# A change to a kernel

A Trainium2 kernel in raw Bass. Each change is traced through the code before it is run; then its result is given, and at the end why.

## The inputs

From the reference program:

~~~python
D_MODEL = 1024
BATCH = 1
SEQ = 512
DEPTH = 2
DEC_BATCH = 8
DEC_SEQ = 8
PAST_LEN = 1024
PAGE_SIZE = 128
N_A = DEPTH // 2
N_B = DEPTH - N_A
A_HEADS = 8
A_DK = 128
A_DV = 128
A_QK = A_HEADS * A_DK
A_VD = A_HEADS * A_DV
QKV_W = 2 * A_QK + A_VD
A_IN = QKV_W + A_VD + 2 * A_HEADS
A_CONV = 4
A_CHUNK = 64
B_HEADS = 8
B_DH = 64
B_VD = 2 * B_DH
B_QD = 2 * B_HEADS * B_DH
B_KVD = B_QD + B_HEADS * B_VD
ROPE_THETA = 10000.0
Q_BLOCK = 128
D_FF = 2816
F_CONV = 3
EPS = 1e-6
kernel_name = 'yoco_gdn_diffattn_convffn_step'
_drawn_inputs = setup_inputs
def setup_inputs(seed: int = 0) -> dict:
    key = jax.random.key(seed)
    ks = iter(jax.random.split(key, 40))
    f32 = jnp.float32
    def nrm(shape, scale):
        return jax.random.normal(next(ks), shape, f32) * scale
    def gain(shape):
        return 1.0 + nrm(shape, 0.02)
    n_pages = PAST_LEN // PAGE_SIZE
    n_used = DEC_BATCH * n_pages
    n_pool = n_used + max(n_used // 4, 1)
    page_table = jax.random.permutation(next(ks), n_pool)[:n_used].reshape(
        DEC_BATCH, n_pages).astype(jnp.int32)
    A = jax.random.uniform(next(ks), (N_A, A_HEADS), f32, 1.0, 16.0)
    dt = jnp.exp(jax.random.uniform(next(ks), (N_A, A_HEADS), f32, math.log(1e-3), math.log(1e-1)))
    return {
        'x_prompt': nrm((BATCH, SEQ, D_MODEL), 1.0),
        'x_sample': nrm((DEC_BATCH, DEC_SEQ, D_MODEL), 1.0),
        'state_delta': nrm((N_A, DEC_BATCH, A_HEADS, A_DK, A_DV), 0.1),
        'state_dconv': nrm((N_A, DEC_BATCH, A_CONV - 1, QKV_W), 1.0),
        'state_fconv': nrm((DEPTH, DEC_BATCH, F_CONV - 1, D_FF), 1.0),
        'cache_k': nrm((n_pool, PAGE_SIZE, 2 * B_HEADS, B_DH), 1.0),
        'cache_v': nrm((n_pool, PAGE_SIZE, B_HEADS, B_VD), 1.0),
        'page_table': page_table,
        'a_norm': gain((N_A, D_MODEL)),
        'a_w_in': nrm((N_A, D_MODEL, A_IN), D_MODEL ** -0.5),
        'a_conv_w': nrm((N_A, A_CONV, QKV_W), A_CONV ** -0.5),
        'a_A_log': jnp.log(A),
        'a_dt_bias': dt + jnp.log(-jnp.expm1(-dt)),
        'a_o_gain': gain((N_A, A_DV)),
        'a_w_out': nrm((N_A, A_VD, D_MODEL), A_VD ** -0.5),
        'kv_norm': gain((D_MODEL,)),
        'w_kv': nrm((D_MODEL, B_KVD), D_MODEL ** -0.5),
        'b_norm': gain((N_B, D_MODEL)),
        'b_w_q': nrm((N_B, D_MODEL, B_QD), D_MODEL ** -0.5),
        'b_lambda': nrm((N_B, 4, B_DH), 0.1),
        'b_subln': gain((N_B, B_VD)),
        'b_w_out': nrm((N_B, B_HEADS * B_VD, D_MODEL), (B_HEADS * B_VD) ** -0.5),
        'f_norm': gain((DEPTH, D_MODEL)),
        'f_w_up': nrm((DEPTH, D_MODEL, 2 * D_FF), D_MODEL ** -0.5),
        'f_conv_w': nrm((DEPTH, F_CONV, D_FF), F_CONV ** -0.5),
        'f_w_down': nrm((DEPTH, D_FF, D_MODEL), D_FF ** -0.5),
        'final_norm': gain((D_MODEL,)),
    }
def setup_inputs(seed=0):
    import zlib
    import numpy as np
    out = dict(_drawn_inputs(seed))
    spreads = {}
    factors = {'a_o_gain': 3.75, 'kv_norm': 2.85, 'b_norm': 5.566, 'b_subln': 6.295, 'final_norm': 2.79}
    for name, (base, spread) in spreads.items():
        noise = np.random.default_rng([zlib.crc32(name.encode()), seed]).standard_normal(out[name].shape)
        drawn = base * np.exp(spread * noise) if base else spread * noise
        out[name] = __import__('jax').numpy.asarray(drawn.astype(out[name].dtype))
    for name, factor in factors.items():
        out[name] = (out[name] * factor).astype(out[name].dtype)
    return out
~~~

## The kernel

This version passes the check below. Parts that the changes do not touch are left out, as marked.

~~~python
from contextlib import ExitStack
import concourse.bass as bass
from concourse import mybir
F32 = mybir.dt.float32
FR = mybir.dt.float32r
I32 = mybir.dt.int32
BF = mybir.dt.bfloat16
ALU = mybir.AluOpType
ACT = mybir.ActivationFunctionType
AX = mybir.AxisListType
P = 128
D = 1024
KB = D // P
SEQ = 512
NS = 8
TS = 8
ST = NS * TS
T = SEQ + ST
HALF = T // 2
TD = T + ST
NT = SEQ // P
H = 8
# ... lines 23 to 43 left out
FB, NB, FT = (0, 8, 16), (8, 8, 6), 2 * NF + 3 * KB
TB = (0, 24, 48)
DELTA_LINKS = 18
C_ID, C_ONE, C_PROMPT, C_SAMPLE = 0, 128, 256, 768
# ... lines 48 to 54 left out
C_END = 2706
O_BASE = 16512
O_HT = 0
# ... lines 58 to 60 left out
O_C = O_RB + T
O_SM = O_C + 2720
O_S = O_SM + 1100
O_NT = O_S + H * P
O_W = O_NT + 2 * KB * TD
O_R = O_W + 12288
END = 53144
def yoco_step(nc, io):
# ... lines 69 to 75 left out
    with ctx:
# ... lines 77 to 86 left out
        PS = ctx.enter_context(nc.psum_tensor("PS", [P, 8, 512], F32))
# ... lines 88 to 100 left out
        def at(off, *shape):
            n = size(shape)
            return shaped(place(off, n, F32), shape)
# ... lines 104 to 112 left out
        hT = at(O_HT, KB, T)
        xh, xl = at_r(O_NT, KB, TD), at_r(O_NT + KB * TD, KB, TD)
        xh_f, xl_f = as_f(O_NT, KB, TD), as_f(O_NT + KB * TD, KB, TD)
        acc, sq, rb = at(O_ACC, T), at(O_SQ, T), at(O_RB, T)
        C = at(O_C, C_END)
        ident, ones = C[:, C_ID:C_ID + P], C[:, C_ONE:C_ONE + P]
# ... lines 119 to 128 left out
        gT = small(KB, 6)
        hgT = small(2)
        eps = small(1)
# ... lines 132 to 148 left out
        NU = NT * H + 4
# ... lines 150 to 154 left out
        esum, nrm = small(3, NU), small(2 * NU)
# ... lines 156 to 167 left out
        class Slots:
            def __init__(self, off, n, cols, raw=None):
# ... lines 170 to 177 left out
                self.hi = [at_r(off + (n + 2 * i) * w, KB, cols) for i in range(n)]
                self.lo = [at_r(off + (n + 2 * i + 1) * w, KB, cols) for i in range(n)]
# ... lines 180 to 182 left out
        inW = Slots(O_W, 2, P)
        oq = O_W + 6 * KB * P
        qkvT = at(oq, NQ, T)
        oz = oq + NQ * T
        zT = at(oz, H, T)
        o = oz + H * T
        X = at(oq, NT + 1, D)
# ... lines 190 to 199 stand in the diff
        tailA = at(o + 4 * LA + NQ * RA, NQ, TA)
        rowsA = at(o + 4 * LA + NQ * (RA + TA), QKV)
        gB = at(O_NT, 16, 512)
        gA = at(O_NT + 16 * 512, 16, 512)
        assert O_NT + 32 * 512 == oq
        SS = at(O_NT, 4, 16, P)
        woutA = Slots(o, 2, P)
        vexp = at(oq, 4, 4, P)
# ... lines 208 to 210 left out
        zh, zh_f, zl = at_r(oq + 2 * H * T, H, T), as_f(oq + 2 * H * T, H, T), at_r(oz, H, T)
# ... lines 212 to 278 left out
        kv_split, w_hi, w_lo = sem("kv_split"), sem("w_hi"), sem("w_lo")
        xh_ready, xl_ready, dup = sem("xh_ready"), sem("xl_ready"), sem("dup")
        z_act, up_scl, kv_half = sem("z_act"), sem("up_scl"), sem("kv_half")
        cm_done, cm_evac = sem("cm_done"), sem("cm_evac")
        dve_ch, act_ch, pool_ch = sem("dve_ch"), sem("act_ch"), sem("pool_ch")
        eps_set, convA, siluA, tailA_done = sem("eps_set"), sem("convA"), sem("siluA"), sem("tailA_done")
        sq_ready, sq_used, ab_ev = sem("sq_ready"), sem("sq_used"), sem("ab_ev")
        ab_mm, ab_x, ab_exp, gates = sem("ab_mm"), sem("ab_x"), sem("ab_exp"), sem("gates")
# ... lines 287 to 299 left out
        b_masks, o_sqP, o_hi, o_loD, o_loP, o_samp = (sem(n) for n in (
# ... lines 301 to 315 left out
        B_IN, B_WO, B_DN = 0, [40, 56], [48, 64]
        M_WO = [40, 48]
        W_IN, W_WO, W_UP, W_KV = 0, [32, 120], [40, 128], 108
        X_A, X_Z, X_F, X_KV = 0, 8, [14, 30], 22
        def one_of(i, n=1):
            return slice(i * n, (i + 1) * n) if isinstance(i, int) else bass.ds(i * n, n)
# ... lines 322 to 325 left out
        def two(v):
            return v.rearrange("p (a b) -> p a b", a=2)
        def bc(v, n):
            return v.unsqueeze(2).to_broadcast([v.shape[0], v.shape[1], n])
# ... lines 330 to 336 left out
            def link(self, ins):
                self.n += 1
                ins.then_inc(self.s, 1)
                self.eng.wait_ge(self.s, self.off + self.n)
# ... lines 341 to 354 left out
        def turns(groups):
            if len(groups) == 1:
                return [(r, groups[0]) for r in range(1, ROUNDS + 1)]
            first, second = groups
# ... lines 359 to 374 left out
        def _(sp):
            with nc.allow_non_contiguous_dma(reason="small rows"):
                sp.dma_start(C[:, 0:C_PROMPT], consts[:, 0:C_PROMPT]).then_inc(ld_c, 16)
# ... lines 378 to 383 left out
                for n in range(2):
                    sp.dma_start(inW.raw[n], w_in[:, :, n * P:(n + 1) * P]).then_inc(ld_in[n], 16)
# ... lines 386 to 388 left out
                sp.dma_start(C[:, C_PROMPT:C_END], consts[:, C_PROMPT:C_END]).then_inc(ld_pt, 16)
# ... lines 390 to 397 left out
            def stream(w, slots, sems, iters, done, base, started=False):
                if not started:
                    first_two(w, slots, sems)
                with sp.Fori(1, iters) as i:
                    for n in range(2):
                        sp.wait_ge(done, base + 2 * i + (n - 1))
                        sp.dma_start(slots[n], w[:, :, bass.ds(2 * P * i + n * P, P)]).then_inc(sems[n], 16)
# ... lines 405 to 417 left out
            for m in range(4):
                if m >= 2:
                    sp.wait_ge(w_lo, W_WO[0] + m - 1)
# ... lines 421 to 429 left out
            for m in range(4, KB):
                sp.wait_ge(w_lo, W_WO[0] + m - 1)
                out_weights(m, woutS[m % 2])
            for m in range(6):
                if m < 2:
                    sp.wait_ge(w_lo, W_WO[0] + KB - 1 + m)
                else:
                    sp.wait_ge(cm_done, M_WO[0] - 1 + (m - 2) // 2)
                out_weights(m, woutS[m])
            for u in range(4):
                if u == 3:
                    sp.wait_ge(cm_done, M_WO[0] + 1)
# ... lines 442 to 447 left out
            sp.wait_ge(cm_done, M_WO[0] + 2)
            out_weights(7, woutS[1])
            def ffn(l):
                w = f_w_up[l].rearrange("(k p) n -> p k n", p=P)
                w_down = f_w_down[l].rearrange("(k p) n -> p k n", p=P)
                sp.wait_ge(cm_done, M_WO[l] + 1)
# ... lines 454 to 457 left out
                for p in range(3):
                    b0, nb = FB[p], NB[p]
                    with sp.Fori(0 if p else 1, nb // 2) as i:
                        for j in range(2):
                            for v in range(2):
                                sp.wait_ge(w_lo, 4 * i + (W_UP[l] + TB[p] + 2 * j + v - 3))
# ... lines 464 to 466 left out
                    with sp.Fori(0, 2) as i:
                        for m in range(4):
                            sp.wait_ge(w_lo, 4 * i + (W_UP[l] + TB[p] + 2 * nb + m - 3))
                            sp.dma_start(upW.raw[m][:, 0:nb, :], w_down[:, b0:b0 + nb, bass.ds(4 * P * i + m * P, P)]
                                         ).then_inc(ld_up[m], 16)
                if l == 0:
                    for n in range(2):
                        sp.wait_ge(w_lo, W_UP[0] + FT - 2 + 2 * n)
# ... lines 475 to 511 left out
            def page(cache, slot, landed, n, free=None, count=None):
# ... lines 513 to 515 left out
                sp.dma_start(slot, cache[bass.ds(idx, 1)].rearrange("a p h d -> p (a h d)")).then_inc(landed, 16)
# ... lines 517 to 564 left out
        def _(pe):
            def mm(out, lhsT, rhs, start=True, stop=True):
                return nc.tensor.matmul(out, lhsT, rhs, start=start, stop=stop)
            def tr(out, in_, n=P):
                return nc.tensor.transpose(out, in_, ident[0:n, 0:n])
            pe.wait_ge(ld_c, 16)
            for m in range(KB):
# ... lines 572 to 580 left out
                tr(PS[:, b + 1, 0:ST], X[0:ST, NT, m * P:(m + 1) * P], ST).then_inc(xt_done, 1)
                if m == 1:
# ... lines 583 to 585 left out
                    tr(PS[:, 0, 48:50], rowsH[0:2, 0:P], 2).then_inc(ct_done, 1)
# ... lines 587 to 590 left out
                for c in range(8 * (m - 5), 8 * (m - 4)):
                    last = tr(PS[:, 2 + 5 * (c // 12), RA * (c % 12):RA * (c % 12 + 1)], rowsI[0:RA, c * P:(c + 1) * P], RA)
            last.then_inc(ct_done, 1)
            def mm3(out, wh, wl, h, l, start, stop):
                mm(out, wh, h, start, False)
                mm(out, wh, l, False, False)
                return mm(out, wl, h, False, stop)
            def norm(n, bank, whole=True, tokens=None, col=0):
                pe.wait_ge(acc_ready, n + 1)
                for h in range(2 if whole else 0):
                    last = mm(PS[:, bank + h, 0:HALF], ones, acc[:, h * HALF:(h + 1) * HALF])
                if tokens is not None:
                    for t in range(NT):
                        mm(PS[:, tokens, col + t:col + t + 1], acc[:, t * P:(t + 1) * P], ones[:, 0:1])
                    e = slice(col + NT, col + NT + 1)
                    mm(PS[0:ST, tokens, e], acc[:, SEQ:T], ones[:, 0:1])
                    last = mm(PS[ST:P, tokens, e], acc[:, SEQ:T], ones[:, 0:1])
                last.then_inc(nrm_mm, 1)
            def channels3(n2, w, wbase, h, l, base, heads=False, first=0, sums=False):
                with pe.Fori(first, n2) as i:
                    for n in range(2):
                        pe.wait_ge(w_lo, 2 * i + (wbase + n + 1))
                        pe.wait_ge(cm_evac, base + 2 * i + (n + 1))
                        for f in range(2):
                            c = slice(f * HALF, (f + 1) * HALF)
                            if heads and n == 0 and f:
                                pe.wait_ge(o_samp, 1)
                            for k in range(KB):
                                if heads and n == 0 and f == 0:
                                    pe.wait_ge(o_loP if k % 2 else o_loD, k // 2 + 1)
                                last = mm3(PS[:, 2 * n + f, 0:HALF], w.hi[n][:, k, :], w.lo[n][:, k, :],
# ... lines 622 to 636 stand in the diff
                        pe.wait_ge(up_act, NF * l + 2 * i + (FB[p] + j + 1))
                        if entry and j:
                            pe.wait_ge(rb_ready, 2 + 2 * l)
                            pe.wait_ge(ct_evac, 3 + l)
                        for v in range(2):
                            n = 2 * j + v
                            if p:
                                pe.wait_ge(dn_ev, 16 * l + 8 * p + n + 1)
                            if entry and n < 2:
                                pe.wait_ge(cm_evac, B_WO[l] + 9 + n)
                            pe.wait_ge(w_lo, 4 * i + (W_UP[l] + TB[p] + n + 1))
                            for h in range(2):
                                c = slice(h * HALF, (h + 1) * HALF)
                                for k in range(KB):
                                    if entry and n == 0 and h == 0:
                                        pe.wait_ge(xl_ready, X_F[l] + k + 1)
                                    last = mm3(PS[:, 2 * n + h, 0:HALF], upW.hi[n][:, k, :], upW.lo[n][:, k, :],
# ... lines 654 to 661 left out
            def down(l, p):
# ... lines 663 to 670 left out
                with pe.Fori(0, 2) as i:
                    for n in range(4):
# ... lines 673 to 677 left out
                        else:
                            pe.wait_ge(cm_evac, 4 * i + (B_DN[l] + n - 1))
                        pe.wait_ge(w_lo, 4 * i + (W_UP[l] + TB[p] + 2 * nb + n + 1))
# ... lines 681 to 688 left out
            def in_tile(n, f, ks):
                c = slice(f * HALF, (f + 1) * HALF)
                for k in ks:
                    if n == 0 and f == 0:
                        pe.wait_ge(xl_ready, X_A + k + 1)
                    last = mm3(PS[:, 2 * n + f, 0:HALF], inW.hi[n][:, k, :], inW.lo[n][:, k, :],
                               xh[:, k, c], xl[:, k, c], k == 0, k == KB - 1)
                return last
            pe.wait_ge(w_lo, W_IN + 1)
# ... lines 698 to 700 left out
            last.then_inc(cm_done, 1)
            pe.wait_ge(w_lo, W_IN + 2)
            pe.wait_ge(ct_evac, 2)
            for f in range(2):
                last = in_tile(1, f, range(KB))
# ... lines 706 to 734 stand in the diff
                last = tr(PS[0:TA, 4 + b // 4, (b % 4) * P:(b % 4 + 1) * P], tailA[:, b, :])
            last.then_inc(tail_done, 1)
            channels3(16, inW, W_IN, xh, xl, B_IN, first=15)
            pe.wait_ge(tail_evac, 1)
            pe.wait_ge(cm_evac, B_IN + 31 + 2)
            for b in range(16, NQ):
                last = tr(PS[0:TA, 4 * (b // 4 - 4), (b % 4) * P:(b % 4 + 1) * P], tailA[:, b, :])
            last.then_inc(tr_done, 1)
            def turn_out(c, g, src, bank):
                pe.wait_ge(f_sc, 2 * c + g + 1)
                for u in range(4):
                    last = tr(PS[:, bank, u * P:(u + 1) * P], src[:, u, :])
                last.then_inc(f_tr, 1)
            def conv_turn(l):
                pe.wait_ge(ld_rf, 32 * (l + 1))
                for j in range(NF):
                    last = tr(PS[:, 6, RF * j:RF * (j + 1)], rowsE[0:RF, j * P:(j + 1) * P], RF)
                last.then_inc(ct_done, 1)
            def out_piece(n):
                m, k0 = n // 2, 4 * (n % 2)
                if k0 == 0:
                    pe.wait_ge(w_lo, W_WO[0] + m + 1)
                    pe.wait_ge(cm_evac, M_WO[0] - KB + m + 1)
# ... lines 758 to 760 left out
                if k0:
                    last.then_inc(cm_done, 1)
# ... lines 763 to 886 left out
            mm(PS[:, 7, 0:64], ones, gx16.rearrange("p a b -> p (a b)")).then_inc(s_dec, 1)
            delta((0,), NT, True, NT - 1)
            def state(n):
                u, c = n // 2, 2 * (n % 2)
                pe.wait_ge(s_vexp, u + 1)
                if n == 1:
                    pe.wait_ge(cm_evac, M_WO[0] + 2)
# ... lines 894 to 910 left out
            for m in range(KB):
                if m >= 4:
                    pe.wait_ge(cm_evac, B_WO[0] + m - 1)
# ... lines 914 to 917 left out
                last.then_inc(cm_done, 1)
# ... lines 919 to 942 left out
            def kv_steps(n, h, t):
                for j in range(KB // 2):
# ... lines 945 to 947 left out
                    hi, lo = kv_hi[h][:, j, :], kv_lo[h][:, j, :]
# ... lines 949 to 951 left out
            for n in range(6):
                for h in range(2):
                    pe.wait_ge(kv_split, 2 * n + h + 1)
                    for t in range(NT + 1):
                        if h == 0 and n == 0 and t in (0, 2, 4):
                            pe.wait_ge(cm_evac, B_DN[0] + 7 + t // 2)
# ... lines 958 to 1046 left out
            def d_turn_probs(s):
# ... lines 1048 to 1050 left out
                tr(PS[0:ST, 6, P:2 * P], Pd[:, PAST:PAST + ST]).then_inc(d_pt, 1)
# ... lines 1052 to 1068 left out
            def pair(p, s):
                first = s is None
# ... lines 1071 to 1092 left out
            def first_tile(n, f, ks):
                c = slice(f * HALF, (f + 1) * HALF)
                for k in ks:
                    if n == 0 and f == 0:
                        pe.wait_ge(o_loP if k % 2 else o_loD, k // 2 + 1)
# ... lines 1098 to 1102 left out
            mm(PS[:, K_BANK[1], :], ones, hsq).then_inc(hn_mm, 1)
            d_turn_probs(NS - 1)
            d_values(NS - 1, range(NPG + 1))
            pe.wait_ge(w_lo, W_WO[1] + 1)
            pe.wait_ge(cm_evac, B_WO[1] + 2)
# ... lines 1108 to 1111 left out
            mm(PS[:, 5, :], ones, sqs.rearrange("p a b -> p (a b)")).then_inc(hn_mm, 1)
            first_tile(0, 0, range(4, KB))
            pe.wait_ge(w_lo, W_WO[1] + 2)
            first_tile(1, 0, range(KB))
            pe.wait_ge(o_samp, 1)
            first_tile(0, 1, range(KB)).then_inc(cm_done, 1)
            first_tile(1, 1, range(KB)).then_inc(cm_done, 1)
# ... lines 1119 to 1134 left out
            pe.wait_ge(cm_evac, B_DN[1] + 8 + 2)
# ... lines 1136 to 1149 left out
        @block.vector
        def _(dve):
            V = nc.vector
            ch = Chain(dve, dve_ch)
            link = ch.link
            def copy(out, in_):
# ... lines 1156 to 1163 stand in the diff
            V.memset(padA[0][:, 0:CA - 1], 0.0).then_inc(convA, 1)
            V.memset(padA[1][:, 0:CA - 1], 0.0).then_inc(convA, 1)
            def low(k, base, n):
                dve.wait_ge(xh_ready, base + k + 1)
                if n is None:
                    tt(xl[:, k, 0:T], hT[:, k, :], xh_f[:, k, 0:T], ALU.subtract).then_inc(xl_ready, 1)
                else:
                    V.scalar_tensor_tensor(xl[:, k, 0:T], hT[:, k, :], gT[:, k, n:n + 1], xh_f[:, k, 0:T],
                                           ALU.mult, ALU.subtract).then_inc(xl_ready, 1)
            def double(base):
                dve.wait_ge(xl_ready, base + 8)
                copy(xl[:, :, T:TD], xl_f[:, :, SEQ:T]).then_inc(dup, 1)
            for m in range(KB):
                b = 3 + 2 * (m % 2)
                dve.wait_ge(xt_done, m + 1)
                copy(hT[:, m, :], PS[:, b:b + 2, :].rearrange("p a n -> p (a n)")[:, 0:T]).then_inc(h_ready, 1)
                if m == 1:
                    dve.wait_ge(ct_done, 1)
                    copy(gT.rearrange("p a b -> p (a b)"), PS[:, 0, 0:48]).then_inc(ct_evac, 1)
                    link(copy(hgT, PS[:, 0, 48:50]))
                    link(V.tensor_scalar(hgT[:, 1:2], hgT[:, 1:2], 1.0 - LAM_INIT, None, ALU.mult))
                    dve.wait_ge(ct_evac, 1)
                if m:
# ... lines 1187 to 1193 stand in the diff
                r = SEQ - HALF
                tt(pad[:, taps_:taps_ + HALF], PS[:, b, 0:HALF], rb[:, 0:HALF], ALU.mult)
                tt(pad[:, taps_ + HALF:taps_ + SEQ], PS[:, b + 1, 0:r], rb[:, HALF:SEQ], ALU.mult)
                return tt(pad[:, SEQ + taps_:SEQ + taps_ + NS * (taps_ + TS)].rearrange(
                    "p (s x) -> p s x", s=NS)[:, :, taps_:taps_ + TS],
                    PS[:, b + 1, r:HALF].rearrange("p (s x) -> p s x", s=NS),
                    rb[:, SEQ:T].rearrange("p (s x) -> p s x", s=NS), ALU.mult)
            def conv_pair(i):
                for n in range(2):
                    pad, cv, tp = padA[n], cvA[n], taps[n]
                    link(copy(tp, cstA[:, block_of(2 * i + n), :].rearrange("p a b -> p (a b)")))
                    dve.wait_ge(cm_done, 2 * i + (n + 1))
                    dve.wait_ge(convA, 2 * i + (n + 1))
                    dve.wait_ge(tailA_done, 2 * i + (n + 1))
                    pads(padA[n], 2 * n, CA - 1).then_inc(cm_evac, 1)
# ... lines 1209 to 1211 left out
                    dve.wait_ge(cm_evac, 2 * i + (n + 3))
# ... lines 1213 to 1219 left out
                            link(ins)
                        else:
                            ins.then_inc(convA, 1)
            dve.wait_ge(rb_ready, 1)
            conv_pair(0)
# ... lines 1225 to 1231 stand in the diff
            link(tt(sp1, sp1, bu(dtb, NT + 1), ALU.add))
            V.scalar_tensor_tensor(sp2, sp1, -1.0, sp1, ALU.mult, ALU.max).then_inc(ab_x, 1)
            dve.wait_ge(ab_exp, 1)
            link(V.tensor_scalar(beta, beta, 1.0, None, ALU.add))
            link(V.reciprocal(beta, beta))
# ... lines 1237 to 1239 left out
            for hh in range(2):
                r = slice(64 * hh, 64 * hh + 64)
# ... lines 1242 to 1249 left out
            with dve.Fori(2, NQ // 2) as i:
                ch.enter(10 * i + (-20))
                conv_pair(i)
                ch.leave(10, NQ // 2 - 2)
            link(V.tensor_reduce(seq4, C[:, C_SEQ16:C_SEQ16 + 16].rearrange("p (j i) -> p i j", j=4), AX.X, ALU.add))
# ... lines 1255 to 1262 stand in the diff
                for n in range(2):
                    dve.wait_ge(cm_done, NQ + 2 * i + (n + 1))
                    tt(two(zT[:, one_of(2 * i + n), :].rearrange("p a b -> p (a b)")), halves(2 * n),
                       two(rb), ALU.mult).then_inc(cm_evac, 1)
            with dve.Fori(0, 3) as i:
# ... lines 1268 to 1271 left out
            V.scalar_tensor_tensor(rowc, C[:, C_MAP + 1:C_MAP + 2], nlam, C[:, C_MAP:C_MAP + 1], ALU.mult,
                                   ALU.add).then_inc(lam_ok, 1)
            nP = NT * H
            by_w = nrm[:, 0:2 * nP].rearrange("p (t w h) -> p t w h", t=NT, w=2)
# ... lines 1276 to 1278 left out
            copy(scal[:, 4, nP:NU], nrm[:, 2 * nP + 4:2 * NU])
# ... lines 1280 to 1296 left out
            def out_early(m):
                dve.wait_ge(cm_done, M_WO[0] - KB + m + 1)
                tt(hT[:, m, 0:SPLIT], PS[:, 6 + m % 2, 0:SPLIT], hT[:, m, 0:SPLIT], ALU.add).then_inc(cm_evac, 1)
            def decay(u):
                dve.wait_ge(gpe[0], ROUNDS * NT + 7)
                tt(SS[:, u], SS[:, u], bc(egS[:, u, :], P), ALU.mult).then_inc(s_decay, 1)
# ... lines 1303 to 1430 left out
            def residual(base, xbase=None, n=None, done=None):
                for m in range(KB):
                    if done is None:
                        dve.wait_ge(cm_done, base + m + 1)
# ... lines 1435 to 1438 left out
                    tt(two(hT[:, m, :]), halves(banks), two(hT[:, m, :]), ALU.add).then_inc(cm_evac, 1)
# ... lines 1440 to 1445 left out
            for m in range(KB + 3):
                if m < KB:
                    dve.wait_ge(cm_done, M_WO[0] + m + 1)
                    tt(hT[:, m, SPLIT:T], PS[:, m % 4, 0:T - SPLIT], hT[:, m, SPLIT:T], ALU.add).then_inc(cm_evac, 1)
# ... lines 1450 to 1454 left out
            def gated(l, p, w, m):
                with dve.Fori(0, NB[p] // 2) as i:
                    ch.enter(8 * i)
                    for n in range(2):
# ... lines 1459 to 1483 left out
                        tt(av[n][:, SEQ:T].rearrange("p (s x) -> p s x", s=NS),
                           cv[:, SEQ + CF - 1:LF].rearrange("p (s x) -> p s x", s=NS)[:, :, 0:TS],
                           v1[:, r:HALF].rearrange("p (s x) -> p s x", s=NS), ALU.mult).then_inc(up_act, 1)
                        dve.wait_ge(act_hi, 2 * i + (blocks + 1))
                        blk = bass.ds(2 * i + n, 1)
                        tt(actL[:, blk, :].rearrange("p a b -> p (a b)"), av[n],
                           actH_f[:, blk, :].rearrange("p a b -> p (a b)"), ALU.subtract).then_inc(act_lo, 1)
                    ch.leave(8, NB[p] // 2)
            def ffn(l):
# ... lines 1493 to 1500 left out
                for p in range(3):
                    gated(l, p, w, m)
                    base = FT * l + TB[p] + 2 * NB[p]
                    if p < 2:
                        for c in range(KB):
                            dve.wait_ge(ft_done, base + c + 1)
                            tt(two(hT[:, c, :]), halves(2 * (c % 4)), two(hT[:, c, :]), ALU.add).then_inc(dn_ev, 1)
# ... lines 1508 to 1588 left out
            def d_out(s):
                dve.wait_ge(d_sel, s + 1)
                copy(OT[:, :, SEQ + TS * s:SEQ + TS * (s + 1)], PS[:, 6, ST:2 * ST].rearrange("p (q t) -> p q t", q=H)).then_inc(d_o, 1)
# ... lines 1592 to 1595 left out
            def pair(p, s):
                first = s is None
# ... lines 1598 to 1631 left out
            def head_low(m):
                dve.wait_ge(o_hi, m + 1)
                tt(ol[:, m, 0:SEQ], OT[:, m, 0:SEQ], oh_f[:, m, 0:SEQ], ALU.subtract).then_inc(o_loD, 1)
# ... lines 1635 to 1646 left out
            tt(ol[:, :, SEQ:T], ot_s, oh_f[:, :, SEQ:T], ALU.subtract).then_inc(o_samp, 1)
# ... lines 1648 to 1658 left out
        def _(act):
# ... lines 1660 to 1662 left out
            def f(out, in_, func, **kw):
                return A.activation(out, in_, func, **kw)
            def copy(out, in_):
                return A.activation(out, in_, ACT.Copy)
# ... lines 1667 to 1681 left out
            def high(k, n):
                if n is None:
                    copy(xh[:, k, 0:T], hT[:, k, :]).then_inc(xh_ready, 1)
                else:
                    A.activation(xh[:, k, 0:T], hT[:, k, :], ACT.Copy, scale=gT[:, k, n:n + 1]).then_inc(xh_ready, 1)
            def double(base):
                act.wait_ge(xh_ready, base + 8)
                copy(xh[:, :, T:TD], xh_f[:, :, SEQ:T]).then_inc(dup, 1)
            def weights(w, n):
                copy(w.hi2[n], w.raw2[n]).then_inc(w_hi, 1)
            with nc.allow_non_contiguous_dma(reason="small rows"):
# ... lines 1693 to 1697 left out
                act.dma_start(wab, a_w_in[0].rearrange("(k p) n -> p k n", p=P)[:, :, A_IN - 2 * H:A_IN]).then_inc(ld_sm, 16)
# ... lines 1699 to 1702 left out
            copy(tock, eps)
            act.wait_ge(ct_evac, 1)
            for k in range(KB):
                if k in (2, 3):
                    act.wait_ge(ld_in[k - 2], 16)
                    weights(inW, k - 2)
                act.wait_ge(h_ready, k + 1)
                high(k, 0)
                f(sqb[k], hT[:, k, :], ACT.Square).then_inc(sq_ready, 1)
            for n in range(2):
                act.wait_ge(cm_done, n + 1)
                act.wait_ge(ld_in[n], 32)
# ... lines 1715 to 1722 stand in the diff
                    act.wait_ge(ld_in[n], 16 * i + 32)
                    weights(inW, n)
                act.wait_ge(convA, 2 * i + (n + 3))
                blk = qkvT[:, block_of(2 * i + n), :].rearrange("p a b -> p (a b)")
                f(blk[:, 0:SEQ], cvA[n][:, 0:SEQ], ACT.Silu)
                f(blk[:, SEQ:T].rearrange("p (s x) -> p s x", s=NS),
                  cvA[n][:, SEQ + CA - 1:LA].rearrange("p (s x) -> p s x", s=NS)[:, :, 0:TS],
                  ACT.Silu).then_inc(siluA, 1)
                return blk
            def key_pair(i, refill=2):
                for n in range(2):
                    blk = silu_block(i, n, n >= 2 - refill)
                    act.wait_ge(siluA, 2 * i + (n + 3))
# ... lines 1736 to 1742 stand in the diff
            act.wait_ge(ld_pt, 16 * 5)
            link(f(beta, beta, ACT.Exp, scale=-1.0))
            link(f(sp2, sp2, ACT.Exp, scale=-1.0))
            link(f(alog, alog, ACT.Exp))
            act.wait_ge(cm_done, 5)
            act.wait_ge(ld_in[0], 16 * 4)
            weights(inW, 0)
            f(sp2, sp2, ACT.Ln, bias=one).then_inc(ab_exp, 1)
            key_pair(2, 1)
            with act.Fori(3, H) as i:
                key_pair(i)
# ... lines 1754 to 1765 stand in the diff
                    f(lame, lams, ACT.Exp).then_inc(lam_e, 1)
                if m < H - 2:
                    act.wait_ge(cm_done, NQ + m + 1)
                    act.wait_ge(ld_in[m % 2], 16 * (NQ // 2 + 1 + m // 2 + 1))
                    weights(inW, m % 2)
                act.wait_ge(cm_evac, NQ + m + 3)
                f(zT[:, m, :], zT[:, m, :], ACT.Silu).then_inc(z_act, 1)
            def out_sums(c, raws):
                for g, _ in raws:
                    act.wait_ge(gdv[g], len(R_DVE) * c + len(R_DVE))
                copy(tock, eps)
                for g, src in raws:
                    for u in range(4):
                        last = f(junk[g][:, u * P:(u + 1) * P], src[:, u, :], ACT.Square, accum_out=ssq[:, 4 * g + u:4 * g + u + 1])
# ... lines 1780 to 1789 left out
            def early_weights(m):
                if m >= 2:
                    act.wait_ge(cm_done, M_WO[0] - KB + m - 1)
# ... lines 1793 to 1880 left out
            def out_product(l, w, wfree):
                if l == 0:
                    act.wait_ge(s_out, 16 * 9)
                for m in range(KB):
                    if l and m < KB - 2:
                        act.wait_ge(cm_done, M_WO[l] + m + 1)
                        act.wait_ge(ld_wo[m % 2], PER_WO * l + 16 * (m // 2 + 2))
                        weights(w, m % 2)
                    act.wait_ge(cm_evac, B_WO[l] + m + 3)
# ... lines 1890 to 1895 left out
            def ffn(l):
# ... lines 1897 to 1903 left out
                for p in range(3):
# ... lines 1905 to 1915 left out
                    for m in range(KB if p < 2 else 4):
                        refill(m // 4, m % 4, TB[p] + 2 * NB[p])
                        if l == 0 and p == 2 and m:
                            act.wait_ge(cm_evac, B_DN[l] + m + 2)
                            high(m - 1, None)
                if l == 0:
                    for m in range(3, KB):
                        act.wait_ge(cm_evac, B_DN[l] + m + 3)
# ... lines 1924 to 1936 left out
            def turned(r):
# ... lines 1938 to 1944 left out
                elif r < 10:
                    copy(KTn[:, 4 * c:4 * c + 4, :], src[:, :, 0:ST]).then_inc(kt_ev, 1)
                else:
                    f(QT[:, 4 * c:4 * c + 4, SEQ:T], src[:, :, 0:ST], ACT.Copy, scale=0.125).then_inc(kt_ev, 1)
# ... lines 1949 to 1992 left out
            def d_exp(s):
                act.wait_ge(d_mx, s + 1)
                f(Pd, d_scores, ACT.Exp, bias=dnm, accum_out=dl).then_inc(d_ex, 1)
            def d_pe_copy(s):
                act.wait_ge(d_pt, s + 1)
                copy(PTd[:, 4:8, :].rearrange("p a b -> p (a b)"), PS[:, 5, :])
                copy(PTd[0:ST, 8, :], PS[0:ST, 6, P:2 * P]).then_inc(d_pe, 1)
            def head_log(m, src, dst):
# ... lines 2001 to 2003 left out
                f(dst, src, ACT.Ln, bias=eps, scale=1.0 / P).then_inc(hn_ln, 1)
# ... lines 2005 to 2007 left out
            def pair(p, s):
                first = s is None
# ... lines 2010 to 2052 left out
            f(sqs.rearrange("p a b -> p (a b)"), PS[:, 5, :], ACT.Ln, bias=eps, scale=1.0 / P).then_inc(hn_ln, 1)
# ... lines 2054 to 2064 left out
        def _(pool):
# ... lines 2066 to 2068 left out
            def copy(out, in_):
                return G_.tensor_copy(out, in_)
# ... lines 2071 to 2074 left out
            def low(w, n, idx):
                pool.wait_ge(w_hi, idx + 1)
                G_.tensor_tensor(w.lo2[n], w.raw2[n], w.hi_f[n], ALU.subtract).then_inc(w_lo, 1)
            def square_sum(m, evac, cols):
                pool.wait_ge(cm_evac, evac)
                link(mul(sq[:, cols], hT[:, m, cols], hT[:, m, cols]))
                link(G_.tensor_tensor(acc[:, cols], acc[:, cols], sq[:, cols], ALU.add))
            def out_product(l, w):
                for m in range(KB):
                    if m < KB - 2:
                        low(w, m % 2, W_WO[l] + m + 2)
                    pool.wait_ge(cm_evac, B_WO[l] + m + 3)
# ... lines 2087 to 2095 left out
            for m in range(KB):
                if m in (2, 3):
                    low(inW, m - 2, W_IN + m - 2)
                pool.wait_ge(sq_ready, m + 1)
                G_.tensor_tensor(acc, acc, sqb[m], ALU.add).then_inc(sq_used, 1)
                pool.wait_ge(sq_used, m + 1)
            pool.sem_inc(acc_ready, 1)
            with pool.Fori(0, NQ // 2) as i:
                ch.enter(2 * i)
                for n in range(2):
                    pool.wait_ge(w_hi, 2 * i + (n + 3))
                    G_.tensor_tensor(inW.lo2[n], inW.raw2[n], inW.hi_f[n], ALU.subtract).then_inc(w_lo, 1)
                    pool.wait_ge(cm_evac, 2 * i + (n + 3))
# ... lines 2109 to 2117 left out
            def stage(groups, it, sample):
                first = C_SAMPLE if sample else C_PROMPT
                upper = C[:, first:first + P]
                for g in groups:
# ... lines 2122 to 2128 left out
                    mul(u4(G[:, GX, :]), bu(upper, 4), bc(gateS if sample else gst[g], P)).then_inc(stgP[g], 1)
# ... lines 2130 to 2186 left out
            pool.wait_ge(cm_evac, B_IN + 34)
# ... lines 2188 to 2191 left out
            mul(gx16, bc(gateS, 16), bu(seq16, 4)).then_inc(s_gx, 1)
# ... lines 2193 to 2200 left out
            for u in range(4):
                v = gA[:, VN, u * P:(u + 1) * P]
                mul(vexp[:, u], bu(v, 4), bc(seq4, P)).then_inc(s_vexp, 1)
# ... lines 2204 to 2210 left out
            def ffn(l):
# ... lines 2212 to 2214 left out
                def refill(i, n, t):
                    pool.wait_ge(w_hi, 4 * i + (W_UP[l] + t + n + 5))
                    G_.tensor_tensor(upW.lo2[n], upW.raw2[n], upW.hi_f[n], ALU.subtract).then_inc(w_lo, 1)
# ... lines 2218 to 2245 left out
            pool.sem_inc(w_lo, 12)
            pool.wait_ge(rb_ready, 3)
            copy(ident_b, ident).then_inc(b_masks, 1)
            copy(causal_b, C[:, C_CAUSAL:C_CAUSAL + P]).then_inc(b_masks, 1)
            copy(new_b, C[:, C_NEW:C_NEW + NS * ST]).then_inc(b_masks, 1)
# ... lines 2251 to 2277 left out
            for m in range(1, H, 2):
                pool.wait_ge(o_hi, m + 1)
                G_.tensor_tensor(ol[:, m, 0:SEQ], OT[:, m, 0:SEQ], oh_f[:, m, 0:SEQ], ALU.subtract).then_inc(o_loP, 1)
# ... lines 2281 to 2336 left out
~~~

## The check

Each version is built for the chip and then run in the instruction-level simulator with its race detector on. The run must end, and the outputs must be finite and agree with the reference within bounds. A version can fail by a data race, a semaphore race, a deadlock, NaN or inf, wrong values, a read of memory that it has not written, or a refusal by the build. The simulator fills memory that was never written with NaN and refuses most reads of bytes that still belong to an earlier tile.

## Change 1, to the kernel above

~~~diff
--- before.py
+++ after.py
@@ -190,10 +190,11 @@
         rowsG = at(oq + (NT + 1) * D, D)
         rowsH = at(oq + (NT + 2) * D, P)
         rowsI = at(oq + 6400, QKV)
-        wab, wabg = at(oq + 9600, KB, 16), at(oq + 9728, KB, 16)
-        abT = at(oq + 6400, TD)
+        wab, wabg = at(oq + 9600, KB, 16), at(oq + 9728, KB, 32)
+        abT = at(oq + 6400, 256)
         sqb, sqn = [zT[:, k, :] for k in range(KB)], [sq, acc]
-        sqh = [at(O_S + n * P, P) for n in range(2)]
+        sqh = [at(O_S + n * ST, ST) for n in range(2)]
+        onehot, sumT = at(O_S + 640, 64), at(O_S + 704, 256)
         padA = [at(o + n * LA, LA) for n in range(2)]
         cvA = [at(o + 2 * LA + n * LA, LA) for n in range(2)]
         cstA = at(o + 4 * LA, NQ, RA)
@@ -622,15 +623,15 @@
                                            h[:, k, c], l[:, k, c], k == 0, k == KB - 1)
                         last.then_inc(cm_done, 1)
                         if sums:
-                            norm_sums(i + (-1), n)
-            def norm_sums(i, n):
+                            norm_sums(i + (-1), n, sums == "first")
+            def norm_sums(i, n, first=False, last=False):
+                def row(r):
+                    return onehot[:, bass.ds(32 - r, 32)] if not isinstance(i, int) else onehot[:, 32 - r:64 - r]
                 pe.wait_ge(sq_ready, 2 * i + (KB + n + 1))
                 for t in range(NT):
-                    mm(PS[:, 4, bass.ds(2 * i + (16 * t + n), 1)] if not isinstance(i, int) else
-                       PS[:, 4, 16 * t + 2 * i + n:16 * t + 2 * i + n + 1], sqn[n][:, t * P:(t + 1) * P], ones[:, 0:1])
-                mm(PS[:, 6, one_of(i)],
-                   sqh[n], ones[:, 0:1], n == 0, n == 1
-                   ).then_inc(sq_used, 1)
+                    mm(PS[32 * t:32 * t + 32, 4, 0:P], row(2 * i + n), sqn[n][:, t * P:(t + 1) * P],
+                       first and n == 0, last and n == 1)
+                mm(PS[0:32, 6 - n, 0:ST], row(i), sqh[n], first, last).then_inc(sq_used, 1)
             def up(l, p):
                 def pair(i, entry):
                     for j in range(2):
@@ -706,29 +707,32 @@
             last.then_inc(cm_done, 1)
             norm(0, 4, True, 5, 400)
             pe.wait_ge(ab_x, 1)
-            for h in range(2):
-                for k in range(KB):
-                    last = mm(PS[0:16, 6 + h, 0:HALF], wabg[:, k, :], hT[:, k, h * HALF:(h + 1) * HALF],
-                              k == 0, k == KB - 1)
+            for k in range(KB):
+                for t in range(NT):
+                    mm(PS[32 * t:32 * t + 32, 7, 0:P], wabg[:, k, :], hT[:, k, t * P:(t + 1) * P], k == 0, k == KB - 1)
+                last = mm(PS[0:32, 6, 0:ST], wabg[:, k, :], hT[:, k, SEQ:T], k == 0, k == KB - 1)
             last.then_inc(ab_mm, 1)
-            channels3(2, inW, W_IN, xh, xl, B_IN, first=1, sums=True)
+            channels3(2, inW, W_IN, xh, xl, B_IN, first=1, sums="first")
             pe.wait_ge(ab_ev, 1)
-            for t in range(NT + 1):
-                last = tr(PS[:, 7, 16 * t:16 * t + 16], abT[0:16, t * P:(t + 1) * P], 16)
-            last.then_inc(ab_mm, 1)
+            tr(PS[:, 7, 0:P], abT[:, 0:P])
+            tr(PS[:, 7, P:P + 32], abT[0:32, P:2 * P], 32).then_inc(ab_mm, 1)
             pe.wait_ge(ld_pt, 16 * 5)
             channels3(H, inW, W_IN, xh, xl, B_IN, first=2, sums=True)
             channels3(H + 1, inW, W_IN, xh, xl, B_IN, first=H)
             for n in range(2):
-                norm_sums(H - 1, n)
+                norm_sums(H - 1, n, last=True)
             pe.wait_ge(gates, 1)
             for c, tri, end in ((0, C_PROMPT, ones), (NT * H, C_SAMPLE, C[:, C_SAME:C_SAME + P])):
                 v = gateS if c else gate[:, 0:NT, :].rearrange("p a h -> p (a h)")
                 n = 4 if c else NT * H
-                mm(PS[:, 5, c:c + n], C[:, tri:tri + P], v)
-                last = mm(PS[:, 5, NU + c:NU + c + n], end, v)
+                mm(PS[:, 7, c:c + n], C[:, tri:tri + P], v)
+                last = mm(PS[:, 7, NU + c:NU + c + n], end, v)
             last.then_inc(ab_mm, 1)
-            channels3(15, inW, W_IN, xh, xl, B_IN, first=H + 1)
+            channels3(14, inW, W_IN, xh, xl, B_IN, first=H + 1)
+            pe.wait_ge(ab_ev, 2)
+            tr(PS[:, 4, 0:P], sumT[:, 0:P])
+            tr(PS[:, 4, P:P + 32], sumT[0:32, P:2 * P], 32).then_inc(ab_mm, 1)
+            channels3(15, inW, W_IN, xh, xl, B_IN, first=14)
             pe.wait_ge(tailA_done, 24 + 2)
             pe.wait_ge(ab_exp, 2)
             for b in range(16):
@@ -1156,8 +1160,10 @@
                 return V.tensor_copy(out, in_)
             def tt(out, a, b, op):
                 return V.tensor_tensor(out, a, b, op)
-            V.memset(sqh[0], 0.0)
-            V.memset(sqh[1], 0.0)
+            V.memset(onehot[:, 0:32], 0.0)
+            V.memset(onehot[:, 33:64], 0.0)
+            V.memset(onehot[:, 32:33], 1.0)
+            V.memset(wabg[:, :, 16:32], 0.0)
             V.memset(eps, EPS).then_inc(eps_set, 1)
             V.memset(zero, 0.0)
             V.memset(one, 1.0).then_inc(eps_set, 1)
@@ -1187,7 +1193,7 @@
                     low(m - 1, X_A, 0)
             low(KB - 1, X_A, 0)
             dve.wait_ge(ld_sm, 16)
-            tt(wabg, wab, bc(gT[:, :, 0], 16), ALU.mult).then_inc(ab_x, 1)
+            tt(wabg[:, :, 0:16], wab, bc(gT[:, :, 0], 16), ALU.mult).then_inc(ab_x, 1)
             dve.wait_ge(ct_done, 2)
             copy(cstA[:, :, :].rearrange("p (a b) c -> p a (b c)", a=2), PS[:, 2:8:5, 0:12 * RA]).then_inc(ct_evac, 1)
             def pads(pad, b, taps_):
@@ -1225,7 +1231,7 @@
             conv_pair(1)
             dve.wait_ge(ld_pt, 16 * 5)
             dve.wait_ge(ab_mm, 2)
-            ab = PS[:, 7, 0:16 * (NT + 1)].rearrange("p (t c) -> p t c", c=16)
+            ab = PS[:, 7, 0:32 * (NT + 1)].rearrange("p (t c) -> p t c", c=32)
             dve.wait_ge(rb_ready, 1)
             link(tt(beta, ab[:, :, 0:H], bc(rt, H), ALU.mult))
             link(tt(sp1, ab[:, :, H:2 * H], bc(rt, H), ALU.mult))
@@ -1255,8 +1261,8 @@
             link(tt(lamt, lamv[:, 0::2, :], lamv[:, 1::2, :], ALU.mult))
             V.tensor_reduce(lams, lamt, AX.X, ALU.add).then_inc(lam_v, 1)
             dve.wait_ge(ab_mm, 3)
-            link(copy(esum[:, 0, :], PS[:, 5, 0:NU]))
-            link(copy(esum[:, 2, :], PS[:, 5, NU:2 * NU]))
+            link(copy(esum[:, 0, :], PS[:, 7, 0:NU]))
+            link(copy(esum[:, 2, :], PS[:, 7, NU:2 * NU]))
             copy(scal[:, 0, :], esum[:, 0, :])
             tt(esum[:, 1, :], esum[:, 2, :], esum[:, 0, :], ALU.subtract).then_inc(ab_x, 1)
             def z_pair(i):
@@ -1715,8 +1721,10 @@
                 weights(inW, n)
             norm(0, 4, True, 5, 400)
             act.wait_ge(ab_mm, 1)
-            copy(two(abT[0:16, 0:T]), PS[0:16, 6:8, 0:HALF])
-            copy(abT[0:16, T:TD], PS[0:16, 7, HALF - ST:HALF]).then_inc(ab_ev, 1)
+            copy(abT[:, 0:P], PS[:, 7, 0:P])
+            for n in range(2):
+                last = copy(abT[0:32, P + n * ST:P + (n + 1) * ST], PS[0:32, 6, 0:ST])
+            last.then_inc(ab_ev, 1)
             def silu_block(i, n, refill=True):
                 if refill:
                     act.wait_ge(cm_done, 2 * i + (n + 1))
@@ -1736,7 +1744,7 @@
                     act.wait_ge(sq_used, 2 * i + (KB + n - 1))
                     copy(tock, eps)
                     f(sqn[n][:, 0:SEQ], blk[:, 0:SEQ], ACT.Square)
-                    f(sqh[n][:, n * ST:(n + 1) * ST], blk[:, SEQ:T], ACT.Square).then_inc(sq_ready, 1)
+                    f(sqh[n], blk[:, SEQ:T], ACT.Square).then_inc(sq_ready, 1)
             key_pair(0, 0)
             key_pair(1)
             act.wait_ge(ab_x, 2)
@@ -1754,12 +1762,18 @@
             with act.Fori(H, NQ // 2) as i:
                 for n in range(2):
                     silu_block(i, n)
+            act.wait_ge(sq_used, 3 * KB)
+            copy(sumT[:, 0:P], PS[:, 4, 0:P])
+            for n in range(2):
+                last = copy(sumT[0:32, P + n * ST:P + (n + 1) * ST], PS[0:32, 6 - n, 0:ST])
+            last.then_inc(ab_ev, 1)
             for m in range(H):
                 if m == 4:
-                    act.wait_ge(ab_mm, 3)
+                    act.wait_ge(ab_mm, 4)
                     act.wait_ge(ab_x, 3)
-                    f(nrm[:, 0:2 * NT * H], PS[:, 4, 0:2 * NT * H], ACT.Ln, bias=eps)
-                    link(f(nrm[:, 2 * NT * H:2 * NU], PS[:, 6, 0:8], ACT.Ln, bias=eps))
+                    f(nrm[:, 0:2 * NT * H].rearrange("p (t c) -> p t c", t=NT),
+                      PS[:, 4, 0:P].rearrange("p (t c) -> p t c", t=NT)[:, :, 0:2 * H], ACT.Ln, bias=eps)
+                    link(f(nrm[:, 2 * NT * H:2 * NU], PS[:, 4, P:P + 8], ACT.Ln, bias=eps))
                     f(scal[:, 1:4, :], esum, ACT.Exp)
                     f(nrm, nrm, ACT.Exp, scale=-0.5).then_inc(ab_exp, 1)
                     act.wait_ge(lam_v, 1)
~~~

### Trace

1. The hunks in order.
   - Layout: `wabg` grows to KB×32 at `oq + 9728`. `abT` shrinks to 256 columns. `sqh` becomes two 64-column tiles. `onehot` (64) and `sumT` (256) are new in the `O_S` area.
   - PE `norm_sums`: a one-hot stationary now gives row sums in bank 4 (four quadrants) and in banks 6 and 5 (partitions 0:32).
   - PE gates: the `wabg` product goes to bank 7 by quadrant and to bank 6. Two transposes go into bank 7. The gate sums move from bank 5 to bank 7. `sumT` is turned into bank 4 behind `ab_ev` 2, and `ab_mm` reaches 4.
   - DVE: start-up memsets, a 16-column `wabg` write, stride 32 in `ab`, and `esum` read from bank 7.
   - ACT: new `abT` copies, `sqh` without an offset, `sumT` copies, a wait for `ab_mm` 4, and `nrm` read from bank 4.

2. Layout. `wabg` covers `oq` + 9728..9984. `wab` ends at 9728 and `rowsI` at 6400 + 3072 = 9472, so neither overlaps. In `qkvT` (576 columns a block) the span falls in blocks 16 and 17. `abT` covers 6400..6656, inside its old span. In `O_S` (1024 columns), `sqh` is 0..128, `onehot` 640..704 and `sumT` 704..960, mutually disjoint and inside. Whatever else sits in `O_S`, and who clears the state there and when, is in left-out lines and stays open.

3. Zero columns. Are the new stationary columns 16..31 ever unwritten? `V.memset(wabg[:, :, 16:32], 0.0)` fills them, and the later DVE `tt(wabg[:, :, 0:16], ...)` carries `ab_x`. PE waits for `ab_x` 1. The DVE queue is strict FIFO, and the memset stands many instructions ahead of that increment. All 32 columns are finite.

4. Gate product. For each k, four matmuls write bank 7 at partitions 0, 32, 64 and 96, 128 columns each. Four accumulation groups are open in one bank. The Trainium skill's PSUM page says `first_mm` clears a bank times the quadrants written, and that groups in different quadrants are independent. Each group fills exactly one quadrant, so no start clears another. The sample group is in bank 6. The start partitions are multiples of 32, as column tiles require, and all four share the same row tile. `ct_evac` 2 was awaited earlier, so the DVE read of bank 7 for `cstA` is finished.

5. Turning `abT`. ACT waits for `ab_mm` 1, copies 128 partitions of bank 7, and copies the 64 sample columns twice into 128..256. PE waits for `ab_ev` 1. The first transpose gives column 32t + c, the second gives 128 + c. DVE views 0..160 as t = 5, c = 32 and takes 0:8 and 8:16, so a and b are where they were. Only partitions 0:32 of the second half are read, and those were written.

6. `onehot` values. Column 32 is 1, the rest 0. The slice starting at 32 − r puts the 1 at stationary column r. Trip i = 1, n = 0 gives r = 0, slice 32..64. Trip i = 7, n = 1 gives r = 13, slice 19..51. The final integer calls give r = 14 and 15, slices 18..50 and 17..49. All are within 64. Is `32 - r` on a loop value legal? The printed code adds negative constants to loop values but shows no constant minus one. The expression class is not printed, so this is a residual build risk, not a finding.

7. Who makes `onehot` visible to PE? The memsets precede `eps_set` and the `convA` increments on DVE. ACT waits for `convA` 2i + n + 3 in `silu_block` and then increments `sq_ready`, on which PE waits. That closes the chain.

8. Accumulation in bank 4. `norm_sums(0, 0, first=True)` starts all four quadrants, writing 32 rows by 128 columns. (0, 1) adds, and later calls add through (7, 1), which has stop. Each call contributes zero outside its row r. Does another start clear these bits? Between the calls PE writes banks 0..3 through `channels3` and bank 7 through the transposes. The gate sums follow the last call and also use bank 7. None touches bank 4.
   The earlier `norm(0, 4, True, 5, 400)` used banks 4 and 5. Its ACT stage precedes `key_pair(0)`, whose `sq_ready` PE awaits; the norm body is left out. ACT's read of bank 6 for `abT` also precedes that `sq_ready`.

9. Sample sums. n = 0 uses bank 6 and n = 1 bank 5, each with its own start from `first` and its own stop from `last`. Using bank 5 would collide with the old gate sums, but those now go to bank 7. Row i runs 0..7.

10. Reuse of `sqn` and `sqh`. The `sq_used` increment stays on the last matmul of the call. TensorE completes matmuls in program order, so the old ACT wait still covers all five reads. Totals: 8 from Pool plus 16 from PE gives 24 = `3 * KB`, the new ACT wait. Both last calls precede `gates`, so it can be met.

11. Bank 7 for gates. DVE reads `ab` before it can produce gates, and PE waits for `gates` 1 before writing cols 0..72. With NU = 36 the pieces are 0:32, 36:68, 32:36 and 68:72. Each is a single matmul, and a later start clears only bits, not data. DVE copies after `ab_mm` 3, then raises `ab_x`. PE's tail transposes reach bank 7 for b = 12..15 behind `ab_exp` 2, which ACT issues after `ab_x` 3. Closed.

12. Deadlock test. PE stops at `ab_ev` 2 after pair 13 (tiles 26, 27). ACT raises it after the silu loop to i = 11 and `sq_used` 24, needing only `cm_done` 24. Tiles 26 and 27 need ACT's m = 0 and 1 casts, which come after that increment and need `cm_done` 25 and 26. At m = 2 and 3 ACT casts weights for tiles 28 and 29, needing `cm_done` 27 and 28, which pair 13 supplies before PE stops. It then needs `cm_evac` 30, supplied by `z_pair` for tile 27 after `ab_mm` 3, already given. At m = 4 it waits for `ab_mm` 4, which PE issues once `ab_ev` is 2. Had the transposes stood after pair 14, `channels3` would still have its weights. No cycle appears.

13. Reading the result. `sumT[32t + r, tok]` turns to `[tok, 32t + r]`. ACT's rearranged read takes 0:16 of each 32, matching the old 16t + 2i + n. The sample half holds n = 0 at tokens 0..63 and n = 1 at 64..127, so the transpose gives partition 64n + s and column i, as the old zero-padded `sqh` did. `P:P + 8` selects the eight columns i = 0..7. Rows 16..31 are zero and finite.
    Bank 4 is overwritten by PE only after `ab_ev` 2, and again by the tail only after `ab_exp` 2, which follows both Ln reads. `ab_mm` is incremented in sequence by PE alone in the printed lines, so DVE's wait for 3 has one meaning.

14. Weighing. The riskiest new access is the long-lived accumulation in bank 4 across four quadrants. It is closed by `first and n == 0` with no other start in that bank, and by `pe.wait_ge(ab_ev, 2)` before reuse. What stays open is the unseen use of `O_S` + 640..960 and the reversed expression `32 - r`; no printed line turns either into a fault. The forecast is that the version passes.

Verdict before the run: it passes the check (chance of passing: 75 in 100).

### Result

The version was refused by the build.

~~~text
AssertionError: a register-held lhsT / LDWEIGHTS address is not supported with float32 operands
  line 720, in _: channels3(H, inW, W_IN, xh, xl, B_IN, first=2, sums=True)
  line 626, in channels3: norm_sums(i + (-1), n, sums == "first")
  line 632, in norm_sums: mm(PS[32 * t:32 * t + 32, 4, 0:P], row(2 * i + n), sqn[n][:, t * P:(t + 1) * P],
  line 568, in mm: return nc.tensor.matmul(out, lhsT, rhs, start=start, stop=stop)
~~~

## Trying a fix

The build refuses an fp32 matmul whose stationary operand has its address in a register. The second argument of `mm` is `lhsT`, and change 1 put `row(2 * i + n)` there. `row` returns `onehot[:, bass.ds(32 - r, 32)]` when r is not an integer. In `channels3(H, ..., first=2, sums=True)` the loop runs i = 2 to 7, so r = 2(i - 1) + n lives in a register. The old code kept that value in the output's column and had static stationary operands. The earlier call, first=1 with bound 2, has one trip, uses the same `row`, and was traced without refusal. Step 6 doubted only the form `32 - r`. A repair that keeps the float32 one-hot slice as `lhsT` has to give every such slice an address fixed at build time. Calling `channels3` once per pair does that for both `row` calls and keeps the one-hot sums.

~~~diff
--- before.py
+++ after.py
@@ -718,5 +718,6 @@
             tr(PS[:, 7, P:P + 32], abT[0:32, P:2 * P], 32).then_inc(ab_mm, 1)
             pe.wait_ge(ld_pt, 16 * 5)
-            channels3(H, inW, W_IN, xh, xl, B_IN, first=2, sums=True)
+            for j in range(2, H):
+                channels3(j + 1, inW, W_IN, xh, xl, B_IN, first=j, sums=True)
             channels3(H + 1, inW, W_IN, xh, xl, B_IN, first=H)
             for n in range(2):
~~~

Six one-trip calls cover pairs 2 to 7 in the old order, with sums for rows 2 to 13. Each has the form that the first=1 call already built with. All waits still count from the same i, so `cm_done`, `sq_used` and the start flags keep their sequence. The remaining risk is a fault that the refusal hid: the unseen users of `O_S` + 640 to 960, or the quadrant sums held open in bank 4. Passing is more likely than not. Chance of passing: 68 in 100.

The patched version passed the check.

The patched version passed, so with one pair per call the stationary slices build, and the outputs, into which the quadrant sums go, agree with the reference; it was not run on a chip. The patch cures the fault for the check and adds no order. It gives up the six-trip PE loop for six traced copies and keeps the one-hot sums. The `bass.ds` branch of `row` stays; that no call reaches it now is likely, not shown.

## Why change 1 failed

The rule comes from the message: a stationary operand of a float32 matmul needs an address fixed while the program is built. `onehot` comes from `at(...)`, which places an `F32` tile. Before the change the loop value selected the output's column, `PS[:, 4, bass.ds(2 * i + (16 * t + n), 1)]`, and `sqn[n][:, t * P:(t + 1) * P]` was fixed, which kept these lines clear of the rule.

On a chip. The build refuses this version, so no program exists and nothing reaches a chip.

The trace in hindsight. Step 6 went wrong. It quoted the right slice and asked "Is `32 - r` on a loop value legal?", but took the doubt to be about subtracting a loop value from a constant. It did not ask whether this operand may have a runtime address at all. Step 14 repeated the misplaced doubt, ranked the bank 4 accumulation as the riskiest access and wrongly forecast a pass.

The printed code shows what moved: the removed line had `bass.ds` in the matmul's output, and the added line puts it into `lhsT`. The other weights inside `channels3`, such as `w.hi[n][:, k, :]`, are indexed only by Python integers, while `i` feeds the semaphore waits. That made a float32 `lhsT` with a loop-dependent address new in the printed lines, and a place to question.

The slice ranges of step 6 and the deciding steps 4, 8, 9 and 10 hold. They could not decide a version that the build refused. The pass of the patched version agrees with them.

To carry over. When a change gives a matmul's stationary operand a slice that depends on a loop value, check that operand's dtype and whether its address is a register: the builder refuses a register-held `lhsT` with float32 operands. Unrolling the loop in Python makes the address static.
